# A change to a kernel

A Trainium2 kernel in raw Bass. Each change is traced through the code before it is run; then its result is given, and at the end why.

## The inputs

From the reference program:

~~~python
D_MODEL = 1024
BATCH = 1
SEQ = 512
DEPTH = 1
DEC_BATCH = 1
DEC_SEQ = 32
PAST_LEN = 256
CHUNK = 64
RET_HEADS = 4
RET_HEAD_DIM = 128
RET_WIDTH = RET_HEADS * RET_HEAD_DIM
CONV_WIDTH = D_MODEL - RET_WIDTH
MIX_WIDTH = RET_WIDTH + CONV_WIDTH
IN_WIDTH = 4 * RET_WIDTH + 2 * CONV_WIDTH
CONV_KERNEL = 31
ROPE_BASE = 10000.0
PEER_HEADS = 8
PEER_KEYS = 128
PEER_EXPERTS = PEER_KEYS * PEER_KEYS
PEER_TOPK = 16
PEER_KEY_DIM = 128
PEER_BLOCK = 256
EPS = 1e-6
kernel_name = 'retention_conformer_peer_stream'
_drawn_inputs = setup_inputs
def setup_inputs(seed: int = 0) -> dict:
    key = jax.random.key(seed)
    ks = jax.random.split(key, 20)
    f32 = jnp.float32
    nrm = lambda k, shape, scale: scale * jax.random.normal(k, shape, f32)
    return {
        'x_prompt': nrm(ks[0], (BATCH, SEQ, D_MODEL), 1.0),
        'x_sample': nrm(ks[1], (DEC_BATCH, DEC_SEQ, D_MODEL), 1.0),
        'state_retention': nrm(ks[2], (DEPTH, DEC_BATCH, RET_HEADS, RET_HEAD_DIM, RET_HEAD_DIM), 1.0),
        'state_conv': nrm(ks[3], (DEPTH, DEC_BATCH, CONV_KERNEL - 1, CONV_WIDTH), 0.5),
        'norm_mix': 1.0 + nrm(ks[4], (DEPTH, D_MODEL), 0.02),
        'w_in': nrm(ks[5], (DEPTH, D_MODEL, IN_WIDTH), D_MODEL ** -0.5),
        'ret_gn_gain': 1.0 + nrm(ks[6], (DEPTH, RET_WIDTH), 0.02),
        'conv_dw': nrm(ks[7], (DEPTH, CONV_KERNEL, CONV_WIDTH), CONV_KERNEL ** -0.5),
        'conv_dw_bias': nrm(ks[8], (DEPTH, CONV_WIDTH), 0.02),
        'conv_ln_gain': 1.0 + nrm(ks[9], (DEPTH, CONV_WIDTH), 0.02),
        'conv_ln_bias': nrm(ks[10], (DEPTH, CONV_WIDTH), 0.02),
        'w_out': nrm(ks[11], (DEPTH, MIX_WIDTH, D_MODEL), MIX_WIDTH ** -0.5),
        'norm_ffn': 1.0 + nrm(ks[12], (DEPTH, D_MODEL), 0.02),
        'peer_query': nrm(ks[13], (DEPTH, D_MODEL, PEER_HEADS * 2 * PEER_KEY_DIM), D_MODEL ** -0.5),
        'peer_sub_keys': nrm(ks[14], (DEPTH, PEER_HEADS, 2, PEER_KEYS, PEER_KEY_DIM), PEER_KEY_DIM ** -0.5),
        'peer_down': nrm(ks[15], (DEPTH, PEER_EXPERTS, D_MODEL), D_MODEL ** -0.5),
        'peer_up': nrm(ks[16], (DEPTH, PEER_EXPERTS, D_MODEL), PEER_HEADS ** -0.5),
        'norm_final': 1.0 + nrm(ks[17], (D_MODEL,), 0.02),
    }
def setup_inputs(seed=0):
    import zlib
    import numpy as np
    out = dict(_drawn_inputs(seed))
    spreads = {}
    factors = {'ret_gn_gain': 39.269,
     'conv_ln_gain': 35.795,
     'conv_ln_bias': 33.03,
     'norm_final': 24.163,
     'norm_ffn': 17.891}
    for name, (base, spread) in spreads.items():
        noise = np.random.default_rng([zlib.crc32(name.encode()), seed]).standard_normal(out[name].shape)
        drawn = base * np.exp(spread * noise) if base else spread * noise
        out[name] = __import__('jax').numpy.asarray(drawn.astype(out[name].dtype))
    for name, factor in factors.items():
        out[name] = (out[name] * factor).astype(out[name].dtype)
    return out
~~~

## The kernel

This version passes the check below. Parts that the changes do not touch are left out, as marked.

~~~python
import math
from contextlib import ExitStack
import numpy as np
import concourse.bass as bass
from concourse import mybir
FP32 = mybir.dt.float32
U32 = mybir.dt.uint32
ALU = mybir.AluOpType
ACT = mybir.ActivationFunctionType
AX = mybir.AxisListType
P = 128
D = 1024
KD = D // P
SEQ, DEC = 512, 32
T = SEQ + DEC
TILES = SEQ // P + 1
ROWS = [P] * (SEQ // P) + [DEC]
SAMPLE = TILES - 1
PAST = 256
HEADS, HD = 4, 128
RW = HEADS * HD
CW = D - RW
CT = CW // P
TAPS = 31
PAD = TAPS - 1
SEC = 512
SECTIONS = (4 * RW + 2 * CW + D) // SEC
S_Q, S_K, S_V, S_G, S_A, S_B, S_OUT = 0, 1, 2, 3, 4, 5, 6
WEIGHT_ORDER = [S_A, S_B, S_Q, S_K, S_V, S_G, S_OUT + 1, S_OUT]
WSLOTS = 3
PH, KEYS, TOPK = 8, 128, 16
EXPERTS = KEYS * KEYS
FOLDED = P // DEC
HT = TILES - 1
VT = HT * PH + PH // FOLDED
HEAD_W = KD * 2 * KEYS
EPS = 1e-6
LOWEST = -3.0e38
SLOTS = 12
DMA_SCRATCH = 8192
GATES = 4
GROUP = 4
GROUPS = TOPK // GROUP
DIAGS = 8
HERE = 2
BUFS = HT
PROJ = 6
# ... lines 48 to 61 left out
    scale = HD ** -0.5
# ... lines 63 to 70 left out
    ident = np.eye(P, dtype=f)
    fold = (np.arange(P)[:, None] % DEC == np.arange(P)[None, :]).astype(f)
    iota = np.broadcast_to(np.arange(TOPK, dtype=f), (P, TOPK))
    parts = [trig.reshape(P, -1), decay.reshape(P, -1), cross.reshape(P, -1), key_decay.reshape(P, -1),
             ident, fold, iota]
    return np.concatenate(parts, axis=1).astype(f)
C_TRIG = 0
C_DECAY = C_TRIG + TILES * HD
C_CROSS = C_DECAY + HEADS * P
C_KDEC = C_CROSS + HEADS * P
C_IDENT = C_KDEC + 2 * HEADS
C_FOLD = C_IDENT + P
C_IOTA = C_FOLD + P
C_WIDTH = C_IOTA + TOPK
G_MIX = 0
G_RET = G_MIX + KD
G_BIAS = G_RET + HEADS
G_LNG = G_BIAS + CT
G_LNB = G_LNG + CT
G_TAPS = G_LNB + CT
G_WIDTH = G_TAPS + CT * TAPS
def gammas(length):
    return [float(np.exp(np.log1p(-np.exp2(-5.0 - h)) * length)) for h in range(HEADS)]
EXT = PAD + SEQ + PAD + DEC
WIDE = EXT - PAD
HALF = T // 2
BLOCKS = ((0, P), (P, T))
def plan():
    def rows(s, *tiles):
        return [("qkvg", s, t) for t in tiles]
    def head(t):
        return [("ret_qT", t), ("ret_kT", t)]
    def scores(t):
        return [("ret_scores", t)]
    def out(t):
        return [("ret_out", t), ("ret_state", t)]
    def back(t):
        return [("ret_yT", t)]
    def mix(t, i):
        return [("mix_out", t, i)]
    def turn(kind, t):
        return [(kind, t, 0), (kind, t, 1)]
    def query(t):
        return [("query", t)]
    def keys(t):
        return [("scores", t)]
    def sums(vt, g):
        return [("sum", vt, g)]
    def blocks(kind):
        return [(kind, b) for b in range(len(BLOCKS))]
    def glu(s, *parts):
        return [("glu", s, c, i) for c, i in parts]
    late = [(c, i) for c in (2, 3) for i in range(2)]
    order = turn("norm_t", 0) + turn("norm_t", 1) + turn("norm_t", 2) + glu(S_A, (0, 0), (1, 0)) + turn("norm_t", 3)
    order += turn("norm_t", SAMPLE) + glu(S_A, (0, 1), (1, 1)) + glu(S_B, (0, 0), (0, 1), (1, 0), (1, 1))
    order += glu(S_A, *late) + glu(S_B, *late) + rows(S_Q, *range(TILES)) + rows(S_K, 0) + rows(S_V, *range(TILES))
    order += blocks("ln_mean") + rows(S_G, 0) + blocks("ln_var") + head(0) + rows(S_K, 1) + scores(0) + rows(S_K, 2)
    order += out(0) + rows(S_K, 3) + back(0) + rows(S_K, SAMPLE) + mix(0, 0) + rows(S_G, 1) + head(1) + mix(0, 1)
    order += scores(1) + rows(S_G, 2) + turn("ffn_t", 0) + out(1) + query(0) + head(2) + keys(0) + rows(S_G, 3)
    order += back(1) + scores(2) + rows(S_G, SAMPLE) + mix(1, 0) + out(2) + mix(1, 1) + head(3) + back(2) + scores(3)
    order += mix(2, 0) + out(3) + turn("ffn_t", 1) + head(4) + query(1) + back(3) + scores(4) + keys(1) + mix(2, 1)
    order += out(4) + mix(3, 0) + back(4) + mix(3, 1) + mix(4, 0) + turn("ffn_t", 2) + mix(4, 1) + query(2)
    order += turn("ffn_t", 3) + keys(2) + sums(0, 2) + query(3) + sums(0, 3) + keys(3) + turn("ffn_t", 4)
    return order + query(4) + sums(1, 0) + keys(4) + sums(1, 1)
def named(text):
    return [tuple(int(p) if p.isdigit() else p for p in word.split(".")) for word in text.split()]
PLAN = plan()
BY = {"norm_t": "dve", "glu": "act", "qkvg": "act", "ln_mean": "dve", "ln_var": "dve", "ret_qT": "act", "ret_kT": "act",
      "ret_scores": "dve", "ret_out": "dve", "ret_state": "dve", "ret_yT": "act", "mix_out": "dve", "ffn_t": "act",
      "query": "act", "scores": "dve"}
JOBS = [name for name in PLAN if name[0] != "sum"]
JOB = {name: n for n, name in enumerate(JOBS)}
EMPTY_ORDER = {"dve": named("""
norm_t.0.0 norm_t.0.1 norm_t.1.0 norm_t.1.1 norm_t.2.0 norm_t.2.1 norm_t.3.0 norm_t.3.1 norm_t.4.0 norm_t.4.1
# ... lines 145 to 156 left out
EMPTIED = {name: n + 1 for order in EMPTY_ORDER.values() for n, name in enumerate(order)}
BANKS = 8
SUM_BANKS = 4
Q_BANKS = SUM_BANKS
FIRST_SUM = JOB[("ffn_t", 3, 0)]
BANK = {name: n % BANKS if n < FIRST_SUM else SUM_BANKS + (n - FIRST_SUM) % (BANKS - SUM_BANKS)
        for name, n in JOB.items()}
BEFORE = {name: [other for other in JOBS[:n] if BANK[other] == BANK[name]][-1:] for name, n in JOB.items()}
BEFORE_SUMS = [[name for name in JOBS if BANK[name] == b][-1] for b in range(SUM_BANKS)]
OPENING = [0, 1, 2, 3, 4, 5, 6, 7, 0, 1, 2, 3, 8, 9, 10, 11]
CYCLE = [4, 5, 6, 7, 0, 1, 2, 3, 8, 9, 10, 11]
SLOT = OPENING + [CYCLE[n % SLOTS] for n in range(VT * TOPK - len(OPENING))]
PLACE = [11, 6, 7, 4, 5, 8, 9, 10, 2, 3, 0, 1]
TURN = [SLOT[:n + 1].count(slot) for n, slot in enumerate(SLOT)]
FORMER = [max((m for m in range(max(0, n - SLOTS), n) if SLOT[m] == slot), default=None)
          for n, slot in enumerate(SLOT)]
def build(nc, x_prompt, x_sample, state_ret, conv_state, weights, head_weights, params, consts, gain_ffn, gain_final,
          experts, y_prompt, y_sample, ret_prompt, ret_sample, conv_prompt, conv_sample):
    ctx = ExitStack()
    with ctx:
        def sb(name, shape, dt=FP32):
            return ctx.enter_context(nc.sbuf_tensor(name, shape, dt))
        def sem(name):
            return ctx.enter_context(nc.semaphore(name))
# ... lines 181 to 185 left out
        xs = sb("xs", [P, TILES, D])
        hn = sb("hn", [P, TILES, D])
        scratch = hn[:, 2:TILES, :].rearrange("p t d -> p (t d)")
        def scratch4(n):
            return scratch[:, n * RW:(n + 1) * RW].rearrange("p (h d) -> p h d", h=HEADS)
# ... lines 191 to 208 left out
        diag = late[:, 0:DIAGS * P].rearrange("p (b n) -> p b n", b=DIAGS)
# ... lines 210 to 216 left out
        state = sb("state", [P, 2, HEADS, HD])
        ones_cw = sb("ones_cw", [P, P])
        neg_half = sb("neg_half", [P, 1])
        sq_sum = sb("sq_sum", [P, 3 * TILES])
        rstd = sb("rstd", [P, 3 * TILES])
        bn = sb("bn", [P, HEADS, 6])
        mv = sb("mv", [P, HEADS, 2])
        ret_rstd = sb("ret_rstd", [P, HEADS])
        var = sb("var", [P, T])
        rot_tmp = sb("rot_tmp", [P, 2 * HEADS * HD // 2])
        rot = [b.rearrange("p (h d) -> p h d", h=2 * HEADS) for b in (rot_tmp[:, :], hn[:, 1, 0:HEADS * HD])]
        cand = rot_tmp[:, 0:TOPK * TOPK]
        cand_cut = rot_tmp[:, TOPK * TOPK:2 * TOPK * TOPK]
        picks_at = C_TRIG + 2 * TOPK * TOPK
        picks = cst[:, C_TRIG:picks_at].rearrange("p (s a b) -> p s a b", s=2, a=TOPK)
        queryT = cst[:, picks_at:picks_at + 2 * T].rearrange("p (s t) -> p s t", s=2)
        trig = cst[:, C_TRIG:C_DECAY].rearrange("p (t c n) -> p t c n", t=TILES, c=2)
        decay = cst[:, C_DECAY:C_CROSS].rearrange("p (h n) -> p h n", h=HEADS)
        cross = cst[:, C_CROSS:C_KDEC].rearrange("p (h n) -> p h n", h=HEADS)
        key_decay = cst[:, C_KDEC:C_IDENT].rearrange("p (c h) -> p c h", c=2)
        ident = cst[:, C_IDENT:C_FOLD]
        fold = cst[:, C_FOLD:C_IOTA]
        iota = cst[:, C_IOTA:C_WIDTH]
        def gate_tanh(t):
            return late[:, t % GATES * RW:(t % GATES + 1) * RW]
# ... lines 242 to 256 left out
        weight = sb("weight", [P, 2, TOPK])
        ps = ctx.enter_context(nc.psum_tensor("ps", [P, 8, SEC], FP32))
        def bank(name):
            return ps[:, BANK[name], :]
        def quarter(name, j):
            return bank(name)[j * DEC:(j + 1) * DEC, 0:P]
        def rows_of(n):
            return ring_rows[:, PLACE[SLOT[n]]]
        s_x = [sem(f"s_x{t}") for t in range(TILES)]
# ... lines 266 to 271 left out
        s_gain2 = sem("s_gain2")
# ... lines 273 to 276 left out
        s_sq = sem("s_sq")
        s_mean = sem("s_mean")
        s_rstd = sem("s_rstd")
# ... lines 280 to 302 left out
        s_turned = sem("s_turned")
        s_out = sem("s_out")
        s_best = sem("s_best")
        s_idx = sem("s_idx")
        s_exp = sem("s_exp")
        s_scale = sem("s_scale")
        s_slot = [sem(f"s_slot{i}") for i in range(SLOTS)]
        s_dot = sem("s_dot")
        s_used = sem("s_used")
        s_diag = sem("s_diag")
        s_acc = sem("s_acc")
        s_yout = sem("s_yout")
        def slot_filled(n):
            return 16 * TURN[n]
        block = ctx.enter_context(nc.Block())
        @block.sync
        def _(sp):
            def x_rows(t):
                rows = x_prompt[t * P:(t + 1) * P, :] if t < SAMPLE else x_sample
                sp.dma_start(xs[0:ROWS[t], t, :], rows).then_inc(s_x[t], 16)
            def weight_rows(s):
                n = WEIGHT_ORDER.index(s)
                sp.dma_start(w_ring[:, n % WSLOTS], weights[s]).then_inc(s_w[n % WSLOTS], 16)
# ... lines 326 to 354 left out
            sp.wait_ge(s_rot, TILES)
            sp.dma_start(first_gain, gain_ffn.to_broadcast([P, D])).then_inc(s_gain1, 16)
            sp.wait_ge(s_yconv, len(BLOCKS))
            sp.dma_start(row_gain, gain_ffn.to_broadcast([P, D])).then_inc(s_gain, 16)
            sp.wait_ge(s_by["dve"], EMPTIED[("ret_state", SAMPLE)])
            sp.dma_start(ret_prompt, state[:, 0]).then_inc(s_retout, 16)
            sp.dma_start(ret_sample, state[:, 1]).then_inc(s_retout, 16)
            sp.wait_ge(s_pe, JOB[("mix_out", SAMPLE, 1)] + 1)
            sp.dma_start(head_flat[1], head_weights[1]).then_inc(s_hw[1], 16)
            sp.wait_ge(s_hn, 2 * TILES)
            for j in range(1, FOLDED):
                sp.dma_start(hn[j * DEC:(j + 1) * DEC, SAMPLE, :], hn[0:DEC, SAMPLE, :]).then_inc(s_rep, 16)
            sp.dma_start(row_gain, gain_final.to_broadcast([P, D])).then_inc(s_gain2, 16)
            for head in range(2, PH):
                if head == 2:
                    sp.wait_ge(s_pe, JOB[("scores", SAMPLE)] + 1)
                else:
                    sp.wait_ge(s_proj, (head - 2) * PROJ)
                sp.dma_start(head_flat[head % 2], head_weights[head]).then_inc(s_hw[head % 2], 16)
            for t in range(TILES):
                sp.wait_ge(s_yout, t + 1)
                out = y_prompt[t * P:(t + 1) * P, :] if t < SAMPLE else y_sample
                sp.dma_start(out, xs[0:ROWS[t], t, :]).then_inc(s_out, 16)
            sp.wait_ge(s_out, 16 * TILES)
            sp.wait_ge(s_convout, 32)
            sp.wait_ge(s_retout, 32)
        @block.gpsimd
        def _(pool):
            nc.gpsimd.memset(neg_half[:, :], -0.5)
            pool.drain()
            means = []
            def inverse_root(out, in_, rows, n, ready):
                nc.gpsimd.tensor_scalar(out=out, in0=in_, scalar1=1.0 / n, scalar2=EPS, op0=ALU.mult, op1=ALU.add)\
                    .then_inc(s_mean, 1)
                means.append(out)
                pool.wait_ge(s_mean, len(means))
                width = out.shape[-1]
                power = neg_half[0:rows, 0:1]
                nc.gpsimd.tensor_tensor(out=out, in0=out, in1=power if width == 1 else power.to_broadcast([rows, width]),
                                        op=ALU.pow).then_inc(ready, 1)
            for t in range(TILES):
                pool.wait_ge(s_sq, t + 1)
                inverse_root(rstd[0:ROWS[t], t:t + 1], sq_sum[0:ROWS[t], t:t + 1], ROWS[t], D, s_rstd)
            half = HD // 2
            def rotary(t):
                r = ROWS[t]
                pool.wait_ge(s_by["act"], EMPTIED[("qkvg", S_K, t)])
                src = z[0:r, t, S_Q:S_K + 1].rearrange("p s (h d) -> p (s h) d", d=HD)
                x1, x2 = src[:, :, 0:half], src[:, :, half:HD]
# ... lines 404 to 412 left out
                nc.gpsimd.tensor_tensor(out=x2, in0=x2, in1=rot[1][0:r], op=ALU.add)
                pool.drain().then_inc(s_rot, 1)
            def decayed_keys(t):
                r = ROWS[t]
                if t:
                    pool.wait_ge(s_pe, JOB[("ret_state", t - 1)] + 1)
                kd = key_decay[0:r, 1 if t == SAMPLE else 0].unsqueeze(2).to_broadcast([r, HEADS, HD])
                k_rot = z[0:r, t, S_K].rearrange("p (h d) -> p h d", h=HEADS)
                nc.gpsimd.tensor_tensor(out=k_dec[0:r], in0=k_rot, in1=kd, op=ALU.mult).then_inc(s_kdec, 1)
            def retention_root(t):
                pool.wait_ge(s_ostat, t + 1)
                heads = 1 if t == SAMPLE else HEADS
                inverse_root(ret_rstd[:, 0:heads], mv[:, 0:heads, 1], P, 1, s_orstd)
            pool.wait_ge(s_cst, 16)
            pool.wait_ge(s_conv, 1)
            rotary(0)
            decayed_keys(0)
# ... lines 430 to 434 left out
            def mixed_root(t):
                pool.wait_ge(s_sq, TILES + t + 1)
                c = TILES + t
                inverse_root(rstd[0:ROWS[t], c:c + 1], sq_sum[0:ROWS[t], c:c + 1], ROWS[t], D, s_rstd)
            def gathers(vt, lo=0, hi=TOPK):
                for k in range(lo, hi):
                    n = vt * TOPK + k
                    if FORMER[n] is not None:
                        pool.wait_ge(s_used, FORMER[n] + 1)
                    pool.indirect_dma_start(rows_of(n), None, experts,
                                            bass.IndirectOffsetOnAxis(ap=expert[:, vt % BUFS, k:k + 1], axis=0))\
                        .then_inc(s_slot[SLOT[n]], 16)
            def final_root(t):
                pool.wait_ge(s_sq, 2 * TILES + t + 1)
                c = 2 * TILES + t
                inverse_root(rstd[0:ROWS[t], c:c + 1], sq_sum[0:ROWS[t], c:c + 1], ROWS[t], D, s_rstd)
            mixed_root(0)
            retention_root(1)
            decayed_keys(2)
            pool.wait_ge(s_idx, 1)
            gathers(0, 0, 1)
            pool.wait_ge(s_pe, JOB[("ret_yT", 1)] + 1)
            gathers(0, 1, 3)
            pool.wait_ge(s_pe, JOB[("qkvg", S_G, SAMPLE)] + 1)
            gathers(0, 3, 5)
            retention_root(2)
            decayed_keys(3)
            pool.wait_ge(s_pe, JOB[("ret_yT", 2)] + 1)
            gathers(0, 5, 6)
            mixed_root(1)
            retention_root(3)
            decayed_keys(4)
            pool.wait_ge(s_pe, JOB[("ret_yT", 3)] + 1)
            gathers(0, 6, 7)
            retention_root(4)
            pool.wait_ge(s_pe, JOB[("ret_yT", 4)] + 1)
            gathers(0, 7, 8)
            mixed_root(2)
            gathers(0, 8, 12)
            mixed_root(3)
            pool.wait_ge(s_pe, JOB[("mix_out", SAMPLE, 0)] + 1)
            gathers(0, 12, 14)
            pool.wait_ge(s_pe, JOB[("mix_out", SAMPLE, 1)] + 1)
            gathers(0, 14, TOPK)
            mixed_root(SAMPLE)
            for vt in range(1, VT):
                pool.wait_ge(s_idx, vt + 1)
                gathers(vt)
            for t in range(TILES):
                final_root(t)
        @block.scalar
        def _(act):
            def square_sum(src, col, rows, junk):
                nc.scalar.activation(junk, src, ACT.Square, accum_out=sq_sum[0:rows, col:col + 1]).then_inc(s_sq, 1)
            turns = iter(EMPTY_ORDER["act"])
            def emptied(name, ins):
                assert next(turns) == name
                ins.then_inc(s_by["act"], 1)
            def filled(name):
                act.wait_ge(s_pe, JOB[name] + 1)
            for t in range(TILES):
                act.wait_ge(s_x[t], 16)
                square_sum(xs[0:ROWS[t], t], t, ROWS[t], hn[0:ROWS[t], t])
            def glu_part(s, c, i):
                name = ("glu", s, c, i)
# ... lines 500 to 526 left out
            def turned_heads(t):
                r = ROWS[t]
                for kind, dst in (("ret_qT", qT), ("ret_kT", kT)):
                    filled((kind, t))
                    src = bank((kind, t)).rearrange("p (h n) -> p h n", h=HEADS)[:, :, 0:r]
                    emptied((kind, t), nc.scalar.activation(dst[:, :, 0:r], src, ACT.Copy))
            def turned_back(t):
                r = ROWS[t]
                filled(("ret_yT", t))
                src = bank(("ret_yT", t))[:, 0:HEADS * r].rearrange("p (h n) -> p h n", h=HEADS)
                for h in range(HEADS):
                    last = nc.scalar.activation(yT[:, h, t * P:t * P + r], src[:, h, 0:r], ACT.Copy,
                                                scale=par[:, G_RET + h:G_RET + h + 1])
                emptied(("ret_yT", t), last)
            def squares(b):
                lo, hi = BLOCKS[b]
                act.wait_ge(s_by["dve"], EMPTIED[("ln_mean", b)])
                nc.scalar.activation(conv[:, :, lo:hi], yT[:, HEADS:KD, lo:hi], ACT.Square).then_inc(s_csq, 1)
            def root(b):
                lo, hi = BLOCKS[b]
                act.wait_ge(s_by["dve"], EMPTIED[("ln_var", b)])
                nc.scalar.activation(conv[:, 0, lo:hi], var[:, lo:hi], ACT.Sqrt).then_inc(s_dev, 1)
            def tanh(b):
                lo, hi = BLOCKS[b]
                act.wait_ge(s_yh, b + 1)
                nc.scalar.activation(conv[:, :, lo:hi], yT[:, HEADS:KD, lo:hi], ACT.Tanh).then_inc(s_yt, 1)
# ... lines 553 to 576 left out
            def mixed_squares(t):
                act.wait_ge(s_by["dve"], EMPTIED[("mix_out", t, 1)])
                if t == 1:
                    act.wait_ge(s_hn, TILES + 1)
                elif t:
                    act.wait_ge(s_pe, JOB[("ret_yT", SAMPLE)] + 1)
                square_sum(xs[0:ROWS[t], t], TILES + t, ROWS[t], hn[0:ROWS[t], t])
            def turned_rows(t):
                r = ROWS[t]
                for i in range(2):
                    name = ("ffn_t", t, i)
                    filled(name)
                    src = bank(name).rearrange("p (k t) -> p k t", k=4)[:, :, 0:r]
                    emptied(name, nc.scalar.activation(hT[:, 4 * i:4 * i + 4, t * P:t * P + r], src, ACT.Copy))
            def first_query(t):
                r = ROWS[t]
                filled(("query", t))
                src = bank(("query", t))[:, 0:2 * P].rearrange("p (s t) -> p s t", s=2)[:, :, 0:r]
                emptied(("query", t), nc.scalar.activation(first_queryT[:, t % 2, :, 0:r], src, ACT.Copy))
            def later_query(head, i):
                act.wait_ge(s_proj, (head - 1) * PROJ + (i + 1))
                if i < 2:
                    dst, src = queryT[:, i, 0:SEQ], ps[:, Q_BANKS + i, :]
                else:
                    dst = queryT[:, :, SEQ:T]
                    src = ps[:, Q_BANKS + 2, 0:2 * DEC].rearrange("p (s t) -> p s t", s=2)
                nc.scalar.activation(dst, src, ACT.Copy).then_inc(s_queries, 1)
            def later_scores(head):
                if head >= 2:
                    act.wait_ge(s_best, (head - 1) * HT)
                for s in range(2):
                    act.wait_ge(s_proj, (head - 1) * PROJ + (4 + s))
                    src = ps[:, Q_BANKS + s, :].rearrange("p (t n) -> p t n", t=HT)
                    nc.scalar.activation(scores[head % 2][:, :, s, :], src, ACT.Copy).then_inc(s_scored, 1)
                act.wait_ge(s_proj, head * PROJ)
                dst = sampleT.rearrange("p (s n) -> p s n", s=2)[:, :, head * DEC:(head + 1) * DEC]
                src = ps[:, Q_BANKS + 2, 0:2 * DEC].rearrange("p (s n) -> p s n", s=2)
                nc.scalar.activation(dst, src, ACT.Copy).then_inc(s_scored, 1)
            def turned_scores():
                act.wait_ge(s_best, (PH - 1) * HT)
                act.wait_ge(s_turned, 1)
                src = ps[:, Q_BANKS, :].rearrange("p (s v n) -> p v s n", s=2, v=2)
                nc.scalar.activation(scores[PH % 2][:, 0:2], src, ACT.Copy).then_inc(s_scored, 1)
            def softmax(vt):
                u = vt % BUFS
                act.wait_ge(s_best, vt + 1)
                nc.scalar.activation(neg_max[:, u:u + 1], best_s[:, u, 0:1], ACT.Copy, scale=-1.0)
                act.drain()
                nc.scalar.activation(gate[:, u, :], best_s[:, u, :], ACT.Exp, bias=neg_max[:, u:u + 1],
                                     accum_out=gate_sum[:, u:u + 1]).then_inc(s_exp, 1)
            def normalized(vt):
                u = vt % BUFS
                act.wait_ge(s_scale, vt + 1)
                nc.scalar.activation(gate[:, u, :], gate[:, u, :], ACT.Copy, scale=gate_scale[:, u:u + 1])
            def group(vt, g):
                base = ident if vt < HT * PH else fold
                ks = slice(g * GROUP, (g + 1) * GROUP)
                act.wait_ge(s_dot, vt * GROUPS + g + 1)
                nc.scalar.activation(gl[:, vt % 2, ks], dots[:, vt % 2, ks], ACT.Gelu_apprx_tanh)
                act.drain()
                for k in range(g * GROUP, (g + 1) * GROUP):
                    ready = nc.scalar.activation(weight[:, vt % 2, k:k + 1], gl[:, vt % 2, k:k + 1], ACT.Copy,
                                                 scale=gate[:, vt % BUFS, k:k + 1])
                    if vt == 0 and g < HERE:
                        ready.then_inc(s_diag, 1)
                if vt == 0 and g < HERE:
                    return
                act.drain()
                for k in range(g * GROUP, (g + 1) * GROUP):
                    n = vt * TOPK + k
                    if n >= DIAGS:
                        act.wait_ge(s_used, n - DIAGS + 1)
                    nc.scalar.activation(diag[:, n % DIAGS, :], base, ACT.Copy, scale=weight[:, vt % 2, k:k + 1])\
                        .then_inc(s_diag, 1)
            def head_tile(vt, behind):
                normalized(vt)
                for g in range(GROUPS):
                    group(vt, g)
                    if g == 2 and vt + 1 < VT:
                        softmax(vt + 1)
                    if g in behind:
                        behind[g]()
            mixed_squares(0)
            rows_in(S_G, 2)
            turned_rows(0)
            act.wait_ge(s_gate, 3)
# ... lines 663 to 693 left out
            def behind(head, m):
                if head + 1 < PH:
                    return {0: {1: lambda: later_query(head + 1, 0), 3: lambda: later_query(head + 1, 1)},
                            1: {1: lambda: later_query(head + 1, 2), 3: lambda: later_scores(head + 1)}}.get(m, {})
                return {1: turned_scores} if m == 0 else {}
            for head in range(1, PH):
                for m in range(HT):
                    head_tile(head * HT + m, behind(head, m))
            def final_squares(t):
                act.wait_ge(s_acc, (PH - 1) * HT + t + 1)
                square_sum(xs[0:ROWS[t], t], 2 * TILES + t, ROWS[t], hn[0:ROWS[t], t])
            head_tile(VT - 2, {1: lambda: [final_squares(t) for t in range(SAMPLE - 1)],
                               3: lambda: final_squares(SAMPLE - 1)})
            head_tile(VT - 1, {})
            act.wait_ge(s_acc, VT)
            square_sum(xs[0:DEC, SAMPLE], 2 * TILES + SAMPLE, DEC, hn[0:DEC, SAMPLE])
        @block.vector
        def _(dve):
            v = nc.vector
            turns = iter(EMPTY_ORDER["dve"])
            def emptied(name, ins):
                assert next(turns) == name
                ins.then_inc(s_by["dve"], 1)
            def filled(name):
                dve.wait_ge(s_pe, JOB[name] + 1)
# ... lines 719 to 721 left out
            def normed(t):
                r = ROWS[t]
                dve.wait_ge(s_rstd, t + 1)
                v.tensor_scalar(out=hn[0:r, t], in0=xs[0:r, t], scalar1=rstd[0:r, t:t + 1], scalar2=None,
                                op0=ALU.mult).then_inc(s_hn, 1)
# ... lines 727 to 747 left out
            def glu(c):
                dve.wait_ge(s_by["act"], EMPTIED[("glu", S_B, c, 1)])
                return v.scalar_tensor_tensor(out=u[:, c, PAD:EXT], in0=conv[:, c, :], scalar=1.0, in1=u[:, c, PAD:EXT],
                                              op0=ALU.add, op1=ALU.mult)
            def tap(c, j):
                gain = par[:, G_TAPS + c * TAPS + j:G_TAPS + c * TAPS + j + 1]
                if j == 0:
                    return v.tensor_scalar(out=conv[:, c, :], in0=u[:, c, 0:WIDE], scalar1=gain,
                                           scalar2=par[:, G_BIAS + c:G_BIAS + c + 1], op0=ALU.mult, op1=ALU.add)
                return v.scalar_tensor_tensor(out=conv[:, c, :], in0=u[:, c, j:j + WIDE], scalar=gain,
                                              in1=conv[:, c, :], op0=ALU.mult, op1=ALU.add)
            def gated(t):
                n = HD if t == SAMPLE else RW
                dve.wait_ge(s_by["act"], EMPTIED[("qkvg", S_G, t)])
                v.scalar_tensor_tensor(out=z[:, t, S_G, 0:n], in0=gate_tanh(t)[:, 0:n], scalar=1.0,
                                       in1=z[:, t, S_G, 0:n], op0=ALU.add, op1=ALU.mult).then_inc(s_gate, 1)
            def mean_off(b):
                name = ("ln_mean", b)
# ... lines 766 to 775 left out
            def square_sums(b):
                lo, hi = BLOCKS[b]
                dve.wait_ge(s_csq, b + 1)
                v.tensor_tensor(out=conv[:, 0:2, lo:hi], in0=conv[:, 0:2, lo:hi], in1=conv[:, 2:4, lo:hi], op=ALU.add)
                dve.drain()
                v.tensor_tensor(out=conv[:, 0, lo:hi], in0=conv[:, 0, lo:hi], in1=conv[:, 1, lo:hi], op=ALU.add)\
                    .then_inc(s_csum, 1)
            def variance(b):
                name = ("ln_var", b)
                filled(name)
                lo, hi = BLOCKS[b]
                emptied(name, v.tensor_scalar(out=var[:, lo:hi], in0=bank(name)[:, 0:hi - lo], scalar1=EPS,
                                              scalar2=None, op0=ALU.add))
# ... lines 789 to 812 left out
            def conv_silu(b):
                lo, hi = BLOCKS[b]
                dve.wait_ge(s_yt, b + 1)
                v.scalar_tensor_tensor(out=yT[:, HEADS:KD, lo:hi], in0=conv[:, :, lo:hi], scalar=1.0,
                                       in1=yT[:, HEADS:KD, lo:hi], op0=ALU.add, op1=ALU.mult).then_inc(s_yconv, 1)
            def four(name, n):
                return bank(name).rearrange("p (h n) -> p h n", h=HEADS)[:, :, 0:n]
# ... lines 820 to 883 left out
            dve.drain()
            v.tensor_tensor(out=channel_sum, in0=channel_sum, in1=channel_pair, op=ALU.add).then_inc(s_conv, 1)
            dve.wait_ge(s_cst, 16)
            mean_off(0)
# ... lines 888 to 906 left out
            def peer_norm(t):
                r = ROWS[t]
                dve.wait_ge(s_rstd, TILES + t + 1)
                gain = row_gain if t else first_gain
                v.scalar_tensor_tensor(out=hn[0:r, t], in0=xs[0:r, t], scalar=rstd[0:r, TILES + t:TILES + t + 1],
                                       in1=gain[0:r, :], op0=ALU.mult, op1=ALU.mult).then_inc(s_hn, 1)
# ... lines 913 to 932 left out
            def scored(vt, s):
                head, m = (vt // HT, vt % HT) if vt < PH * HT else (PH, vt - PH * HT)
                if head:
                    dve.wait_ge(s_scored, 3 * (head - 1) + 1 + (s if head < PH else 0))
                return scores[head % 2][:, m, s, :]
            def top_first(vt):
                top16(scored(vt, 0), sc_cut[:, 0, :], top_s[:, 0, :], top_i[:, vt % 2, 0, :])
            def top_second(vt):
                top16(scored(vt, 1), sc_cut[:, 1, :], top_s[:, 1, :], top_i[:, vt % 2, 1, :])
                dve.drain()
                v.tensor_tensor(out=cand[:, :].rearrange("p (a b) -> p a b", a=TOPK),
                                in0=top_s[:, 0, :].unsqueeze(2).to_broadcast([P, TOPK, TOPK]),
                                in1=top_s[:, 1, :].unsqueeze(1).to_broadcast([P, TOPK, TOPK]), op=ALU.add)
                dve.drain()
            def top_sums(vt):
# ... lines 948 to 963 left out
                dve.drain()
                v.tensor_reduce(out=picked[:, :, :], in_=picks, axis=AX.X, op=ALU.add)
                dve.drain()
                v.scalar_tensor_tensor(out=expert[:, vt % BUFS, :], in0=picked[:, 0, :], scalar=float(KEYS),
                                       in1=picked[:, 1, :], op0=ALU.mult, op1=ALU.add).then_inc(s_idx, 1)
            def gate_scales(vt):
                u = vt % BUFS
                dve.wait_ge(s_exp, vt + 1)
                v.reciprocal(gate_scale[:, u:u + 1], gate_sum[:, u:u + 1]).then_inc(s_scale, 1)
            def tile_of(vt):
                return vt % HT if vt < PH * HT else SAMPLE
            def weigh(vt, g):
                for k in range(g * GROUP, (g + 1) * GROUP):
                    n = vt * TOPK + k
                    dve.wait_ge(s_slot[SLOT[n]], slot_filled(n))
                    last = v.tensor_tensor_reduce(out=rows_of(n)[:, 0:D], in0=rows_of(n)[:, 0:D],
                                                  in1=hn[:, tile_of(vt)], scale=1.0, scalar=0.0, op0=ALU.mult,
                                                  op1=ALU.add, accum_out=dots[:, vt % 2, k:k + 1])
                last.then_inc(s_dot, 1)
            def sum_here(g):
                for k in range(g * GROUP, (g + 1) * GROUP):
                    dve.wait_ge(s_diag, k + 1)
                    v.scalar_tensor_tensor(out=xs[:, 0], in0=rows_of(k)[:, D:2 * D], scalar=weight[:, 0, k:k + 1],
                                           in1=xs[:, 0], op0=ALU.mult, op1=ALU.add).then_inc(s_used, 1)
                    dve.drain()
            def add(vt):
                tile = tile_of(vt)
                rows = ROWS[tile]
                dve.wait_ge(s_used, (vt + 1) * TOPK)
                total = ps[0:rows, 2 * (vt % 2):2 * (vt % 2) + 2, :].rearrange("p b n -> p (b n)")
                v.tensor_tensor(out=xs[0:rows, tile], in0=total, in1=xs[0:rows, tile], op=ALU.add).then_inc(s_acc, 1)
            dve.wait_ge(s_gain1, 16)
            peer_norm(0)
            gated(2)
            ret_out(1)
            ret_state(1)
            dve.wait_ge(s_rot, TILES)
            dve.drain()
            first_scores(0)
            top_first(0)
# ... lines 1004 to 1064 left out
            for vt in range(3, VT - 2):
# ... lines 1066 to 1073 left out
                weigh(vt, 3)
            def final_norm(t):
                r = ROWS[t]
                dve.wait_ge(s_rstd, 2 * TILES + t + 1)
                v.scalar_tensor_tensor(out=xs[0:r, t], in0=xs[0:r, t], scalar=rstd[0:r, 2 * TILES + t:2 * TILES + t + 1],
                                       in1=row_gain[0:r, :], op0=ALU.mult, op1=ALU.mult).then_inc(s_yout, 1)
            gate_scales(VT - 2)
            dve.wait_ge(s_rep, 16 * (FOLDED - 1))
            for g in range(GROUPS):
                weigh(VT - 2, g)
                if g == 1:
                    add(VT - 3)
            gate_scales(VT - 1)
            weigh(VT - 1, 0)
            add(VT - 2)
            weigh(VT - 1, 1)
            weigh(VT - 1, 2)
            weigh(VT - 1, 3)
            dve.wait_ge(s_gain2, 16)
            for t in range(SAMPLE):
                final_norm(t)
            add(VT - 1)
            final_norm(SAMPLE)
        @block.tensor
        def _(pe):
            mm = nc.tensor.matmul
            def open_bank(name):
                for before in BEFORE[name]:
                    pe.wait_ge(s_by[BY[before[0]]], EMPTIED[before])
                return bank(name)
            def done(ins):
                ins.then_inc(s_pe, 1)
            def section(s):
                n = WEIGHT_ORDER.index(s)
                pe.wait_ge(s_w[n % WSLOTS], 16 * (n // WSLOTS + 1))
                return w_ring[:, n % WSLOTS]
            pe.wait_ge(s_ident, 16)
            def transposes(name, sources, r):
                out = open_bank(name)
                for j, src in enumerate(sources):
                    last = nc.tensor.transpose(out[:, j * P:j * P + r], src, ident[0:r, 0:r])
                done(last)
            def row_transposes(kind, t, i):
                transposes((kind, t, i), [hn[0:ROWS[t], t, k * P:(k + 1) * P] for k in range(4 * i, 4 * i + 4)],
                           ROWS[t])
            def glu_part(s, c, i):
                w = section(s)
                out = open_bank(("glu", s, c, i))
                for k in range(KD):
                    last = mm(out[:, 0:HALF], w[:, k, c * P:(c + 1) * P], hT[:, k, i * HALF:(i + 1) * HALF],
                              start=k == 0, stop=k == KD - 1)
                done(last)
# ... lines 1126 to 1135 left out
            def channel_sums(kind, b):
                lo, hi = BLOCKS[b]
                if kind == "ln_mean" and hi > SEQ:
                    hi = WIDE
                out = open_bank((kind, b))
                src = channel_sum if kind == "ln_mean" else conv[:, 0]
                done(mm(out[:, 0:hi - lo], ones_cw[:, :], src[:, lo:hi], start=True, stop=True))
# ... lines 1143 to 1181 left out
            def mix_out(t, i):
                if i == 0:
                    pe.wait_ge(s_yconv, 2 if t else 1)
                    pe.wait_ge(s_by["act"], EMPTIED[("ret_yT", t)])
                rows_times(("mix_out", t, i), yT, section(S_OUT + i), ROWS[t], t * P)
            def sample_scores(out, queries, keys):
                for s in range(2):
                    last = mm(out[:, s * DEC:(s + 1) * DEC], keys[:, s, :], queries[:, s, SEQ:T], start=True, stop=True)
                return last
# ... lines 1191 to 1241 left out
            def sum_up(vt, g):
                first = 0 if vt else HERE
                if g == first and vt >= 2:
                    pe.wait_ge(s_acc, vt - 1)
                elif g == first:
                    if vt == 0:
                        pe.wait_ge(s_used, HERE * GROUP)
                    for before in BEFORE_SUMS[2 * vt:2 * vt + 2]:
                        pe.wait_ge(s_by[BY[before[0]]], EMPTIED[before])
                for k in range(g * GROUP, (g + 1) * GROUP):
                    n = vt * TOPK + k
                    pe.wait_ge(s_diag, n + 1)
                    for half in range(2):
                        last = mm(ps[:, 2 * (vt % 2) + half, :], diag[:, n % DIAGS, :],
                                  rows_of(n)[:, D + half * SEC:D + (half + 1) * SEC], start=k == first * GROUP,
                                  stop=k == TOPK - 1)
                    last.then_inc(s_used, 1)
            def head_tile(vt, behind):
                for g in range(GROUPS):
                    sum_up(vt, g)
                    if g in behind:
                        behind[g]()
            def next_head(head, m):
                if m == 0:
                    return {0: lambda: later_query(head + 1, 0), 2: lambda: later_query(head + 1, 1)}
                if m == 1:
                    return {0: lambda: later_query(head + 1, 2), 2: lambda: later_scores(head + 1)}
                return {}
# ... lines 1270 to 1310 left out
            head_tile(3, {})
            for head in range(1, PH - 1):
                for m in range(HT):
                    head_tile(head * HT + m, next_head(head, m))
            def turn_scores():
                pe.wait_ge(s_scored, (PH - 1) * 3)
                for i in range(4):
                    last = nc.tensor.transpose(ps[:, Q_BANKS, i * P:(i + 1) * P], sampleT[:, i * P:(i + 1) * P],
                                               ident[:, :])
                last.then_inc(s_turned, 1)
            for vt in range((PH - 1) * HT, VT):
                head_tile(vt, {0: turn_scores} if vt == (PH - 1) * HT else {})
_INS = ["x_prompt", "x_sample", "state_ret", "conv_state", "weights", "head_weights", "params", "consts", "gain_ffn",
        "gain_final", "experts"]
_OUTS = [("y_prompt", (SEQ, D)), ("y_sample", (DEC, D)), ("ret_prompt", (P, HEADS, HD)), ("ret_sample", (P, HEADS, HD)),
         ("conv_prompt", (P, CT, PAD)), ("conv_sample", (P, CT, PAD))]
def lay_out(inputs):
    a = {k: np.asarray(v) for k, v in inputs.items()}
    w_all = np.concatenate([a["w_in"][0], a["w_out"][0]], axis=1)
    weights = w_all.reshape(KD, P, SECTIONS, SEC).transpose(2, 1, 0, 3)
    queries = a["peer_query"][0].reshape(KD, P, PH, 2 * KEYS).transpose(2, 1, 0, 3).reshape(PH, P, HEAD_W)
    keys = a["peer_sub_keys"][0].transpose(0, 3, 1, 2).reshape(PH, P, 2 * KEYS)
    def columns(x):
        return x.reshape(-1, P).T
# ... lines 1335 to 1348 left out
def program(nc, arrays):
    args = [nc.dram_tensor(n, arrays[n].shape, FP32, kind="ExternalInput").ap() for n in _INS]
    args += [nc.dram_tensor(n, shape, FP32, kind="ExternalOutput").ap() for n, shape in _OUTS]
    build(nc, *args)
    return nc
# ... lines 1354 to 1363 left out
~~~

## The check

Each version is built for the chip and then run in the instruction-level simulator with its race detector on. The run must end, and the outputs must be finite and agree with the reference within bounds. A version can fail by a data race, a semaphore race, a deadlock, NaN or inf, wrong values, a read of memory that it has not written, or a refusal by the build. The simulator fills memory that was never written with NaN and refuses most reads of bytes that still belong to an earlier tile.

## Change 1, to the kernel above

~~~diff
--- before.py
+++ after.py
@@ -33,6 +33,7 @@
 FOLDED = P // DEC
 HT = TILES - 1
 VT = HT * PH + PH // FOLDED
+QUARTER = D // FOLDED
 HEAD_W = KD * 2 * KEYS
 EPS = 1e-6
 LOWEST = -3.0e38
@@ -132,6 +133,9 @@
     order += out(4) + mix(3, 0) + back(4) + mix(3, 1) + mix(4, 0) + turn("ffn_t", 2) + mix(4, 1) + query(2)
     order += turn("ffn_t", 3) + keys(2) + sums(0, 2) + query(3) + sums(0, 3) + keys(3) + turn("ffn_t", 4)
     return order + query(4) + sums(1, 0) + keys(4) + sums(1, 1)
+def parts(vt):
+    steps = [range(g * GROUP, (g + 1) * GROUP) for g in range(GROUPS)]
+    return steps if vt < VT - 1 else steps[:-1] + [range(k, k + 1) for k in steps[-1]]
 def named(text):
     return [tuple(int(p) if p.isdigit() else p for p in word.split(".")) for word in text.split()]
 PLAN = plan()
@@ -223,6 +227,8 @@
         mv = sb("mv", [P, HEADS, 2])
         ret_rstd = sb("ret_rstd", [P, HEADS])
         var = sb("var", [P, T])
+        gain_quarters = var[:, T - QUARTER:]
+        sample_quarters = xs[:, SAMPLE, 0:QUARTER]
         rot_tmp = sb("rot_tmp", [P, 2 * HEADS * HD // 2])
         rot = [b.rearrange("p (h d) -> p h d", h=2 * HEADS) for b in (rot_tmp[:, :], hn[:, 1, 0:HEADS * HD])]
         cand = rot_tmp[:, 0:TOPK * TOPK]
@@ -311,6 +317,8 @@
         s_used = sem("s_used")
         s_diag = sem("s_diag")
         s_acc = sem("s_acc")
+        s_mean_sq = sem("s_mean_sq")
+        s_guarded = sem("s_guarded")
         s_yout = sem("s_yout")
         def slot_filled(n):
             return 16 * TURN[n]
@@ -365,17 +373,25 @@
             for j in range(1, FOLDED):
                 sp.dma_start(hn[j * DEC:(j + 1) * DEC, SAMPLE, :], hn[0:DEC, SAMPLE, :]).then_inc(s_rep, 16)
             sp.dma_start(row_gain, gain_final.to_broadcast([P, D])).then_inc(s_gain2, 16)
+            for j in range(FOLDED):
+                sp.dma_start(gain_quarters[j * DEC:(j + 1) * DEC, :],
+                             gain_final[:, j * QUARTER:(j + 1) * QUARTER].to_broadcast([DEC, QUARTER])).then_inc(s_gain2, 16)
             for head in range(2, PH):
                 if head == 2:
                     sp.wait_ge(s_pe, JOB[("scores", SAMPLE)] + 1)
                 else:
                     sp.wait_ge(s_proj, (head - 2) * PROJ)
                 sp.dma_start(head_flat[head % 2], head_weights[head]).then_inc(s_hw[head % 2], 16)
-            for t in range(TILES):
+            last = VT * TOPK - 1
+            sp.wait_ge(s_slot[SLOT[last]], slot_filled(last))
+            for t in range(SAMPLE):
                 sp.wait_ge(s_yout, t + 1)
-                out = y_prompt[t * P:(t + 1) * P, :] if t < SAMPLE else y_sample
-                sp.dma_start(out, xs[0:ROWS[t], t, :]).then_inc(s_out, 16)
-            sp.wait_ge(s_out, 16 * TILES)
+                sp.dma_start(y_prompt[t * P:(t + 1) * P, :], xs[:, t, :]).then_inc(s_out, 16)
+            sp.wait_ge(s_yout, TILES)
+            for j in range(FOLDED):
+                sp.dma_start(y_sample[:, j * QUARTER:(j + 1) * QUARTER], sample_quarters[j * DEC:(j + 1) * DEC, :])\
+                    .then_inc(s_out, 16)
+            sp.wait_ge(s_out, 16 * (SAMPLE + FOLDED))
             sp.wait_ge(s_convout, 32)
             sp.wait_ge(s_retout, 32)
         @block.gpsimd
@@ -477,11 +493,18 @@
             pool.wait_ge(s_pe, JOB[("mix_out", SAMPLE, 1)] + 1)
             gathers(0, 14, TOPK)
             mixed_root(SAMPLE)
-            for vt in range(1, VT):
+            for vt in range(1, VT - 1):
                 pool.wait_ge(s_idx, vt + 1)
                 gathers(vt)
-            for t in range(TILES):
+            pool.wait_ge(s_idx, VT)
+            gathers(VT - 1, 0, 12)
+            for t in range(SAMPLE):
                 final_root(t)
+            gathers(VT - 1, 12, TOPK)
+            c = 2 * TILES + SAMPLE
+            pool.wait_ge(s_guarded, 1)
+            nc.gpsimd.tensor_tensor(out=rstd[:, c:c + 1], in0=sq_sum[:, c:c + 1], in1=neg_half[:, 0:1], op=ALU.pow)\
+                .then_inc(s_rstd, 1)
         @block.scalar
         def _(act):
             def square_sum(src, col, rows, junk):
@@ -629,12 +652,13 @@
                 act.wait_ge(s_scale, vt + 1)
                 nc.scalar.activation(gate[:, u, :], gate[:, u, :], ACT.Copy, scale=gate_scale[:, u:u + 1])
             def group(vt, g):
-                base = ident if vt < HT * PH else fold
-                ks = slice(g * GROUP, (g + 1) * GROUP)
+                base = ident if vt < HT * PH else fold[:, 0:DEC]
+                rows = parts(vt)[g]
+                ks = slice(rows[0], rows[-1] + 1)
                 act.wait_ge(s_dot, vt * GROUPS + g + 1)
                 nc.scalar.activation(gl[:, vt % 2, ks], dots[:, vt % 2, ks], ACT.Gelu_apprx_tanh)
                 act.drain()
-                for k in range(g * GROUP, (g + 1) * GROUP):
+                for k in rows:
                     ready = nc.scalar.activation(weight[:, vt % 2, k:k + 1], gl[:, vt % 2, k:k + 1], ACT.Copy,
                                                  scale=gate[:, vt % BUFS, k:k + 1])
                     if vt == 0 and g < HERE:
@@ -642,15 +666,15 @@
                 if vt == 0 and g < HERE:
                     return
                 act.drain()
-                for k in range(g * GROUP, (g + 1) * GROUP):
+                for k in rows:
                     n = vt * TOPK + k
                     if n >= DIAGS:
                         act.wait_ge(s_used, n - DIAGS + 1)
-                    nc.scalar.activation(diag[:, n % DIAGS, :], base, ACT.Copy, scale=weight[:, vt % 2, k:k + 1])\
+                    nc.scalar.activation(diag[:, n % DIAGS, 0:base.shape[-1]], base, ACT.Copy, scale=weight[:, vt % 2, k:k + 1])\
                         .then_inc(s_diag, 1)
             def head_tile(vt, behind):
                 normalized(vt)
-                for g in range(GROUPS):
+                for g in range(len(parts(vt))):
                     group(vt, g)
                     if g == 2 and vt + 1 < VT:
                         softmax(vt + 1)
@@ -706,7 +730,9 @@
                                3: lambda: final_squares(SAMPLE - 1)})
             head_tile(VT - 1, {})
             act.wait_ge(s_acc, VT)
-            square_sum(xs[0:DEC, SAMPLE], 2 * TILES + SAMPLE, DEC, hn[0:DEC, SAMPLE])
+            c = 2 * TILES + SAMPLE
+            nc.scalar.activation(hn[:, 0, 0:QUARTER], sample_quarters, ACT.Square, scale=D ** -0.5,
+                                 accum_out=sq_sum[:, c:c + 1]).then_inc(s_sq, 1)
         @block.vector
         def _(dve):
             v = nc.vector
@@ -973,7 +999,7 @@
             def tile_of(vt):
                 return vt % HT if vt < PH * HT else SAMPLE
             def weigh(vt, g):
-                for k in range(g * GROUP, (g + 1) * GROUP):
+                for k in parts(vt)[g]:
                     n = vt * TOPK + k
                     dve.wait_ge(s_slot[SLOT[n]], slot_filled(n))
                     last = v.tensor_tensor_reduce(out=rows_of(n)[:, 0:D], in0=rows_of(n)[:, 0:D],
@@ -988,10 +1014,28 @@
                     dve.drain()
             def add(vt):
                 tile = tile_of(vt)
-                rows = ROWS[tile]
                 dve.wait_ge(s_used, (vt + 1) * TOPK)
-                total = ps[0:rows, 2 * (vt % 2):2 * (vt % 2) + 2, :].rearrange("p b n -> p (b n)")
-                v.tensor_tensor(out=xs[0:rows, tile], in0=total, in1=xs[0:rows, tile], op=ALU.add).then_inc(s_acc, 1)
+                total = ps[:, 2 * (vt % 2):2 * (vt % 2) + 2, :].rearrange("p b n -> p (b n)")
+                v.tensor_tensor(out=xs[:, tile], in0=total, in1=xs[:, tile], op=ALU.add).then_inc(s_acc, 1)
+            def add_sample(vt):
+                total = ps[:, 2 * (vt % 2), 0:QUARTER]
+                dve.wait_ge(s_used, (vt + 1) * TOPK)
+                if vt == HT * PH:
+                    for j in range(FOLDED):
+                        rows = slice(j * DEC, (j + 1) * DEC)
+                        last = v.tensor_tensor(out=sample_quarters[rows], in0=total[rows],
+                                               in1=xs[0:DEC, SAMPLE, j * QUARTER:(j + 1) * QUARTER], op=ALU.add)
+                else:
+                    last = v.tensor_tensor(out=sample_quarters, in0=total, in1=sample_quarters, op=ALU.add)
+                last.then_inc(s_acc, 1)
+            def final_norm_sample():
+                c = 2 * TILES + SAMPLE
+                dve.wait_ge(s_mean_sq, 1)
+                v.tensor_scalar(out=sq_sum[:, c:c + 1], in0=ps[:, Q_BANKS, 0:1], scalar1=EPS, scalar2=None, op0=ALU.add)\
+                    .then_inc(s_guarded, 1)
+                dve.wait_ge(s_rstd, 3 * TILES)
+                v.scalar_tensor_tensor(out=sample_quarters, in0=sample_quarters, scalar=rstd[:, c:c + 1],
+                                       in1=gain_quarters, op0=ALU.mult, op1=ALU.mult).then_inc(s_yout, 1)
             dve.wait_ge(s_gain1, 16)
             peer_norm(0)
             gated(2)
@@ -1085,15 +1129,17 @@
                     add(VT - 3)
             gate_scales(VT - 1)
             weigh(VT - 1, 0)
-            add(VT - 2)
+            add_sample(VT - 2)
             weigh(VT - 1, 1)
             weigh(VT - 1, 2)
-            weigh(VT - 1, 3)
-            dve.wait_ge(s_gain2, 16)
-            for t in range(SAMPLE):
-                final_norm(t)
-            add(VT - 1)
-            final_norm(SAMPLE)
+            dve.wait_ge(s_gain2, 16 * (1 + FOLDED))
+            for g in range(GROUPS - 1, len(parts(VT - 1))):
+                weigh(VT - 1, g)
+                if g < len(parts(VT - 1)) - 1:
+                    final_norm(g - GROUPS + 1)
+            final_norm(SAMPLE - 1)
+            add_sample(VT - 1)
+            final_norm_sample()
         @block.tensor
         def _(pe):
             mm = nc.tensor.matmul
@@ -1248,16 +1294,23 @@
                         pe.wait_ge(s_used, HERE * GROUP)
                     for before in BEFORE_SUMS[2 * vt:2 * vt + 2]:
                         pe.wait_ge(s_by[BY[before[0]]], EMPTIED[before])
-                for k in range(g * GROUP, (g + 1) * GROUP):
+                for k in parts(vt)[g]:
                     n = vt * TOPK + k
                     pe.wait_ge(s_diag, n + 1)
+                    if vt >= HT * PH:
+                        for j in range(FOLDED):
+                            last = mm(ps[j * DEC:(j + 1) * DEC, 2 * (vt % 2), 0:QUARTER], diag[:, n % DIAGS, 0:DEC],
+                                      rows_of(n)[:, D + j * QUARTER:D + (j + 1) * QUARTER], start=k == 0,
+                                      stop=k == TOPK - 1)
+                        last.then_inc(s_used, 1)
+                        continue
                     for half in range(2):
                         last = mm(ps[:, 2 * (vt % 2) + half, :], diag[:, n % DIAGS, :],
                                   rows_of(n)[:, D + half * SEC:D + (half + 1) * SEC], start=k == first * GROUP,
                                   stop=k == TOPK - 1)
                     last.then_inc(s_used, 1)
             def head_tile(vt, behind):
-                for g in range(GROUPS):
+                for g in range(len(parts(vt))):
                     sum_up(vt, g)
                     if g in behind:
                         behind[g]()
@@ -1320,6 +1373,11 @@
                 last.then_inc(s_turned, 1)
             for vt in range((PH - 1) * HT, VT):
                 head_tile(vt, {0: turn_scores} if vt == (PH - 1) * HT else {})
+            pe.wait_ge(s_sq, 3 * TILES)
+            c = 2 * TILES + SAMPLE
+            for j in range(FOLDED):
+                last = mm(ps[j * DEC:(j + 1) * DEC, Q_BANKS, 0:1], fold[:, 0:DEC], sq_sum[:, c:c + 1], start=True, stop=True)
+            last.then_inc(s_mean_sq, 1)
 _INS = ["x_prompt", "x_sample", "state_ret", "conv_state", "weights", "head_weights", "params", "consts", "gain_ffn",
         "gain_final", "experts"]
 _OUTS = [("y_prompt", (SEQ, D)), ("y_sample", (DEC, D)), ("ret_prompt", (P, HEADS, HD)), ("ret_sample", (P, HEADS, HD)),
~~~

### Trace

1. The diff, hunk by hunk.
   - `QUARTER` = 1024 // 4 = 256. `parts(vt)` gives four ranges of 4, or for vt = 33 three ranges of 4 and four of 1 (VT = 32 + 2 = 34).
   - `gain_quarters` is `var[:, 288:544]`; `sample_quarters` is `xs[:, 4, 0:256]` on 128 partitions.
   - New semaphores: `s_mean_sq`, `s_guarded`.
   - Sync: four gain DMAs on `s_gain2`, a wait on the last gather, and the sample output as four DMAs.
   - Pool: the last gathers are split around `final_root`; the last root becomes a bare `pow`.
   - Scalar: parts, a 32-column diagonal, a new final square.
   - Vector: parts, `add` narrowed to prompt tiles, `add_sample`, `final_norm_sample`, a new tail order.
   - Tensor: four column-tile matmuls for vt 32 and 33, and a closing sum into bank 4.

2. Do the counts of `parts` agree across engines? For vt = 33, `weigh` increments `s_dot` once per part, and 33*4 = 132 came before. ACT waits for 132 + g + 1, g = 0..6, so 133 to 139, and seven `weigh` calls run: g = 0, 1, 2, then 3..6. PE iterates over the same `len(parts(vt))`. For vt = 0 and a middle vt = 16 the four ranges equal the old ones. `s_used` still rises once per k, to 544 in all.

3. Matmul values. `fold[p, c]` is 1 where p % 32 == c, so only columns 0..31 were ever nonzero; taking `fold[:, 0:DEC]` loses nothing. Then ps[32j+m, n] sums diag[p, m] * row[p, D + 256j + n]: sample row m, column quarter j. M = 32, K = 128, N = 256 fp32 is 1 KiB, inside one bank. Output starts 0, 32, 64 and 96 are the column-tile positions.

4. Do the four open groups in one bank clear each other? Each has `start=k == 0` in bank 0 (vt 32) or bank 2 (vt 33). The Trainium skill's PSUM page states that a first matmul clears bits over the bank times the 32-partition quadrants it writes, and that groups in different quadrants are independent. Each j owns one quadrant, so at k = 1 quadrant 0 still has its bits set and accumulates.

5. Bank reuse. vt = 32 waits `s_acc >= 31`, that is `add(30)`, the last reader of banks 0 and 1. vt = 33 waits 32, that is `add(31)`, reader of banks 2 and 3. `add_sample(32)` reads bank 0 after `s_used >= 528` while PE is in bank 2. No conflict. `s_used` sits on the j = 3 matmul, and the skill's TensorE page says matmuls complete in program order, so all four quarters are done.

6. `add_sample(32)`. `vt == HT * PH` holds at 32. For j = 1, out is partitions 32..63, columns 0..255; in0 is PSUM at partition 32; in1 is SBUF partitions 0..31, columns 256..511. Is the mixed start legal? The skill's VectorE page puts the refusal and the hang on two SBUF inputs with different starts; only one input here is SBUF. Does j = 0 destroy what j = 1..3 read? It writes columns 0..255 of partitions 0..31; the others read 256 onwards. All 128 partitions of `sample_quarters` are therefore written before `add_sample(33)` reads them. Between the two stand several `weigh` instructions on the same queue, and `add_sample(33)` waits for `s_used >= 544`, which PE reaches only after ACT has waited for their `s_dot`, so the write is complete before the read. `last.then_inc` raises `s_acc` once: 33, then 34.

7. Could the split of gathers deadlock? Pool issues n = 528..539, then `final_root(0..3)`. These need `s_sq` 11..14. `final_squares(0..2)` run in ACT's tile 32 after g = 1, needing `s_acc` up to 31; `final_squares(3)` after g = 3 needs 32, met by `add(31)` at g = 1 of DVE's tile 32. All of tile 32's gathers were issued already. None needs n = 540 or later. DVE then reaches `weigh(33, 3)`, and pool issues n = 540..543 once the rows about twelve back are used, in tile 33's first group. PE does that group without any later gather. `final_norm(0)` needs `s_rstd` 11, raised by pool before n = 540. No cycle.

8. Sync's wait on `s_slot[SLOT[543]]` compares with that slot's final value; no producer waits for a `y_prompt` or `y_sample` DMA, so it ends. Outputs: 4 + 4 DMAs, `16 * (SAMPLE + FOLDED)` = 128. The sample DMAs follow `s_yout >= 5`, and DVE raises it fifth in `final_norm_sample`.

9. The gain quarters land in `var`. Are its readers done? The DMA follows `s_yconv >= 2` and `s_hn >= 10`; `conv_silu` waits `s_yt` from `tanh`, which ACT issues after `root` read `var`. `inverse_deviation` is left out, but its result has to precede the normalized input of `tanh`. Any alias of `var` in left-out lines is not shown. DVE waits `s_gain2 >= 80`, the full sum of five DMAs, before any use. `gain_final[:, ...]` needs a two-dimensional argument; its shape comes from `lay_out`, partly left out.

10. The tail chain. ACT waits `s_acc >= 34`, squares with scale D ** -0.5 and accumulates column 14 of `sq_sum` on 128 partitions, `s_sq` = 5 + 5 + 4 + 1 = 15. PE waits 15; four N = 1 matmuls give every partition 32j + m the mean square of row m. DVE waits `s_mean_sq`, adds EPS from PSUM into column 14, after PE has read it. Pool waits `s_guarded`, writes `rstd[:, 14]`; `s_rstd` = 5 + 5 + 4 + 1 = 15, which DVE awaits. `neg_half` was memset on 128 partitions.

11. Junk `hn[:, 0, 0:256]` overlaps that of `final_squares(0)`. DVE passed `s_rstd >= 11` (hence that square finished) before raising `s_acc` to 34, which ACT awaits. Closed. Bank 4 was last read by ACT in `turned_scores`, earlier on the queue whose final square releases PE. `fold` sits in `cst` past column 1664, while `queryT` ends at 512 + 1088 = 1600, so it is intact.

12. Diagonal reuse: ACT writes 32 columns of slot n % 8 after `s_used >= n - 7`; PE reads exactly those columns. For n = 543 that is 536, reached from earlier singles.

13. Forecast. No step yields a fault. The riskiest new access is the four accumulation groups open in one bank, closed by one quadrant per j in `ps[j * DEC:(j + 1) * DEC, ...]`; next is the partition-shifted add, closed by its having a single SBUF input. What remains open is left-out aliases of `var` and of the sample tile's upper rows. A pass is expected.

Verdict before the run: it passes the check (chance of passing: 82 in 100).

### Result

The version passed the check.

## Why change 1 passed

A near version was refused by the build:

~~~text
ValueError: I-2475 (InstTensorScalarPtr): ins[0], tensor 'ps', is in PSUM, which the Pool engine (nc.gpsimd) cannot read or write, and the compiler refuses it. Issue this instruction on nc.vector or nc.scalar, or give it a tensor in SBUF
  line 1405, in program: build(nc, *args)
  line 396, in build: @block.gpsimd
  line 505, in _: inverse_root(rstd[:, c:c + 1], ps[:, Q_BANKS, 0:1], P, 1, s_rstd)
  line 402, in inverse_root: nc.gpsimd.tensor_scalar(out=out, in0=in_, scalar1=1.0 / n, scalar2=EPS, op0=ALU.mult, op1=ALU.add)\
~~~

From that version to this one:

~~~diff
--- before.py
+++ after.py
@@ -319,4 +319,5 @@
         s_acc = sem("s_acc")
         s_mean_sq = sem("s_mean_sq")
+        s_guarded = sem("s_guarded")
         s_yout = sem("s_yout")
         def slot_filled(n):
@@ -502,6 +503,7 @@
             gathers(VT - 1, 12, TOPK)
             c = 2 * TILES + SAMPLE
-            pool.wait_ge(s_mean_sq, 1)
-            inverse_root(rstd[:, c:c + 1], ps[:, Q_BANKS, 0:1], P, 1, s_rstd)
+            pool.wait_ge(s_guarded, 1)
+            nc.gpsimd.tensor_tensor(out=rstd[:, c:c + 1], in0=sq_sum[:, c:c + 1], in1=neg_half[:, 0:1], op=ALU.pow)\
+                .then_inc(s_rstd, 1)
         @block.scalar
         def _(act):
@@ -1029,4 +1031,7 @@
             def final_norm_sample():
                 c = 2 * TILES + SAMPLE
+                dve.wait_ge(s_mean_sq, 1)
+                v.tensor_scalar(out=sq_sum[:, c:c + 1], in0=ps[:, Q_BANKS, 0:1], scalar1=EPS, scalar2=None, op0=ALU.add)\
+                    .then_inc(s_guarded, 1)
                 dve.wait_ge(s_rstd, 3 * TILES)
                 v.scalar_tensor_tensor(out=sample_quarters, in0=sample_quarters, scalar=rstd[:, c:c + 1],
~~~

The easiest place to break is the sample tile's final root. Its mean square is formed by the closing matmuls in `ps[:, Q_BANKS, 0:1]`, while the roots are taken on the Pool engine. The deciding rule, stated by the message and by the Trainium skill's PSUM page, is that this engine can neither read nor write PSUM.

The near version called `inverse_root(rstd[:, c:c + 1], ps[:, Q_BANKS, 0:1], P, 1, s_rstd)`. Its `nc.gpsimd.tensor_scalar` took PSUM as `in0`, and the build refused I-2475 for `ins[0]`, tensor 'ps'.

Here `v.tensor_scalar(out=sq_sum[:, c:c + 1], in0=ps[:, Q_BANKS, 0:1], scalar1=EPS, ...)` reads the bank on the Vector engine after `dve.wait_ge(s_mean_sq, 1)` and leaves the sum in SBUF. Pool waits `s_guarded` and runs only the `pow`, whose operands `sq_sum`, `neg_half` and `rstd` are all in SBUF. The write into column 14 is safe because PE has finished reading it when `s_mean_sq` rises. `s_rstd` still reaches 5 + 5 + 4 + 1 = 15, the value of `3 * TILES`.

The trace in hindsight. The forecast was right. Step 10 decided it: it follows the mean square from PE through the Vector engine's PSUM read to Pool's `pow`, with correct counts of 15. It never states that Pool cannot touch PSUM, so the risk that the near version met is traced but not named.

Step 12 is false in "reached from earlier singles": 536 is reached when n = 535 is used, k = 7 in the second group of four; the singles are n = 540 to 543. The wait is still met.

Step 9 rested partly on left-out lines: `inverse_deviation`, aliases of `var`, and the shape of `gain_final` from `lay_out`. The pass settles these for the checked run; on a chip they are not run.

To carry over. When a change moves a reduction onto matmuls whose result feeds a Pool instruction, check the memory of every operand of that Pool instruction: a PSUM operand must first be brought to SBUF by the Vector or Scalar engine, with a semaphore between.
